# A change to a kernel

A Trainium2 kernel in Tile. Each change is traced through the code before it is run; then its result is given, and at the end why.

## The inputs

From the reference program:

~~~python
D_MODEL = 1024
BATCH = 1
SEQ = 512
DEPTH = 1
MIX_WIDTH = D_MODEL
RET_HEADS = 4
RET_DK = MIX_WIDTH // (2 * RET_HEADS)
RET_DV = MIX_WIDTH // (2 * RET_HEADS)
RET_WIDTH = RET_HEADS * RET_DV
RET_CHUNK = 128
DIFF_HEADS = 4
DIFF_DQK = MIX_WIDTH // (4 * DIFF_HEADS)
DIFF_DV = 2 * DIFF_DQK
DIFF_WIDTH = DIFF_HEADS * DIFF_DV
Q_BLOCK = 128
IN_SPLITS = [RET_HEADS * RET_DK, RET_HEADS * RET_DK, RET_WIDTH, RET_WIDTH,
             DIFF_HEADS * 2 * DIFF_DQK, DIFF_HEADS * 2 * DIFF_DQK, DIFF_WIDTH]
IN_COLS = sum(IN_SPLITS)
IN_OFFSETS = [int(o) for o in np.cumsum(IN_SPLITS)[:-1]]
PEER_HEADS = 8
PEER_TOPK = 16
N_KEYS = 128
N_EXPERTS = N_KEYS * N_KEYS
PEER_DQ = 256
PEER_TOKEN_BLOCK = 128
RMS_EPS = 1e-6
NEG_INF = -1e30
CHUNK = 64
EPS = 1e-6
N_HEADS_A = 8
N_KV_A = 2
HEAD_DIM = 64
ROT_DIM = HEAD_DIM // 4
ROPE_THETA = 500000.0
N_IDX_HEADS = 8
IDX_DIM = 32
IDX_ROT_DIM = IDX_DIM // 4
TOPK_MAX = 256
WIDTH_A = N_HEADS_A * HEAD_DIM
N_POOL_GROUPS = 4
def setup_inputs(seed=0):
    out = dict(first_inputs(seed))
    for name, value in second_inputs(seed + 1).items():
        if name != "x":
            out[name + "_2"] = value
    return out
def setup_inputs(seed=0):
    import zlib
    import numpy as np
    out = dict(_drawn_inputs(seed))
    spreads = {}
    factors = {'diff_lambda': 6.481,
     'diff_subln_g': 3.642,
     'norm_ffn_g': 3.312,
     'norm_g_2': 5.734,
     'merge_bias_2': 8.0,
     'q_norm_g_2': 8.0,
     'k_norm_g_2': 8.0}
    for name, (base, spread) in spreads.items():
        noise = np.random.default_rng([zlib.crc32(name.encode()), seed]).standard_normal(out[name].shape)
        drawn = base * np.exp(spread * noise) if base else spread * noise
        out[name] = __import__('jax').numpy.asarray(drawn.astype(out[name].dtype))
    for name, factor in factors.items():
        out[name] = (out[name] * factor).astype(out[name].dtype)
    return out
~~~

## The kernel

This version passes the check below. Parts that the changes do not touch are left out, as marked.

~~~python
from contextlib import ExitStack
import numpy as np
import concourse.bass as bass
import concourse.tile as tile
from concourse import mybir
F32 = mybir.dt.float32
F32R = mybir.dt.float32r
BF16 = mybir.dt.bfloat16
F16 = mybir.dt.float16
I32 = mybir.dt.int32
U32 = mybir.dt.uint32
AF = mybir.ActivationFunctionType
OP = mybir.AluOpType
AX = mybir.AxisListType
P = 128
D = 1024
T = 512
NT = T // P
EPS = 1e-6
NEG = -1e30
GONE = -3e38
TWO_PI = 2.0 * np.pi
LI = 0.8 - 0.6 * float(np.exp(-0.0))
def shape_constants():
# ... lines 25 to 36 left out
    parts["row"] = np.tile(np.arange(float(P)), (P, 1))
    half = r // 64
    parts["blk"] = np.where(half[None, :] <= half[:, None], 0.0, NEG)
    parts["iota"] = np.tile(np.arange(16.0), (P, 1))
    fa = np.float32(500000.0) ** (-np.arange(8, dtype=np.float32) / np.float32(8))
    fi = np.float32(500000.0) ** (-np.arange(4, dtype=np.float32) / np.float32(4))
    parts["freq"] = np.tile(np.concatenate([fa, fi]).astype(np.float32), (P, 1))
    cnt = np.stack([1.0 / np.minimum(np.arange(16) + 1, w) for w in (2, 4, 8, 16)])
    parts["icnt"] = np.tile(cnt.reshape(1, -1), (P, 1))
    at, out = {}, []
    n = 0
    for k, v in parts.items():
        v = np.asarray(v, np.float32)
        at[k] = (n, v.shape[1])
        n += v.shape[1]
        out.append(v)
    return np.ascontiguousarray(np.concatenate(out, axis=1)), at
def bcast_rows(ap, n):
    return bass.AP(tensor=ap.tensor, offset=ap.offset, ap=[[0, P], [1, n]])
class Net:
    def __init__(self, tc, ctx, a, const_at, dbg=None):
# ... lines 58 to 61 left out
        pool = lambda name, bufs=1, **k: ctx.enter_context(tc.tile_pool(name=name, bufs=bufs, **k))
# ... lines 63 to 66 left out
        self.ident = self.const(self.keep, "ident")
        self.xs, self.ei, self.gw, self.s = {}, {}, {}, {}
        self.xd = [self.dram.tile([P, D], F32, name=f"xd{t}") for t in range(NT)]
        self.xnd = {t: self.dram.tile([P, D], F32, name=f"xnd{t}") for t in GATHER}
        self.half = self.keep.tile([P, 16], F32, name="half")
        nc.gpsimd.memset(self.half, -0.5)
        self.picks, self.act = {}, {}
        self.turn = 0
        self.whole = True
        self.last = None
    def behind(self):
        return self.tc.issue_after(self.last.ins) if self.last else ExitStack()
    def load(self, pool, ts, src):
        for t in ts:
            xt = pool.tile([P, D], F32, name=f"x{t % 3}")
            self.nc.sync.dma_start(xt, src(t))
            self.xs[t] = xt
    def const(self, pool, name, **k):
        o, n = self.const_at[name]
        t = pool.tile([P, n], F32, name="c_" + name, **k)
        self.nc.sync.dma_start(t, self.a["consts"][:, o:o + n])
        return t
    def row(self, pool, ap, n, name, **k):
        t = pool.tile([P, n], F32, name=name, **k)
        self.nc.sync.dma_start(t, bcast_rows(ap, n))
        return t
    def show(self, name, ap, idx=None):
        if name in self.dbg:
            o = self.a["dbg_" + name]
            self.nc.sync.dma_start(o if idx is None else o[idx], ap)
    def acc(self):
        return self.ps.tile([P, 512], F32, name="acc", bufs=4)
    def sc(self):
        return self.ps.tile([P, 512], F32, name="sc", bufs=2)
    def sa(self, i):
        return self.acc() if i % 2 else self.sc()
    def tr(self):
        return self.ps.tile([P, 4, P], F32, name="tr", bufs=2)
    def split(self, hi, lo, src, eng=None):
        self.nc.scalar.activation(hi, src, AF.Copy)
        (eng or self.nc.vector).tensor_tensor(lo, src, hi.bitcast(F32), OP.subtract)
    def rstd(self, ss, n, width):
        nc = self.nc
        ms = self.wk.tile([P, 16], F32, name="ms", bufs=3)
        nc.vector.tensor_scalar(ms[:, :n], ss, 1.0 / width, EPS, op0=OP.mult, op1=OP.add)
        r = self.wk.tile([P, 16], F32, name="rstd", bufs=3)
        self.root = nc.gpsimd.tensor_tensor(r[:, :n], ms[:, :n], self.half[:, :n], OP.pow)
        return r
    def norm(self, out, x, g, scratch=None):
        nc = self.nc
        ss = self.wk.tile([P, 1], F32, name="ss", bufs=3)
        nc.scalar.activation(out if scratch is None else scratch, x, AF.Square, accum_out=ss)
        r = self.rstd(ss, 1, D)
        nc.vector.scalar_tensor_tensor(out, x, r[:, :1], g, op0=OP.mult, op1=OP.mult)
    def tsplit(self, hl, src, k0, i, bank=None, whole=None):
        nc = self.nc
        for j in range(0, src.shape[1] // P, 4):
# ... lines 124 to 127 left out
            if len(hl) == 1:
                nc.scalar.activation(hl[0][at], p, AF.Copy)
            else:
                self.split(hl[0][at], hl[1][at], p)
            if whole is not None:
                nc.scalar.activation(whole[:, j:j + 4, :], p, AF.Copy)
    def pair(self, n):
        if n == 1 and self.whole:
            if self.lone:
                return self.tp.tile([P, 8, P], F32, name="Tone"),
            return self.tp.tile([P, 8, P], F32, name="Thi", padded_shape=[P, 8, self.tpn * P]),
        hi = self.tp.tile([P, 8, n * P], F32R, name="Thi", padded_shape=[P, 8, self.tpn * P])
        lo = self.tp.tile([P, 8, n * P], F32R, name="Tlo", padded_shape=[P, 8, self.tpn * P])
        return hi, lo
    def weights(self, w, c0, n, nk, whole=False):
        nc = self.nc
        v = lambda b: b[:, :2 * n].rearrange("p (a n) -> p a n", a=2)
        for kk in range(0, nk, 2):
            self.turn += 1
            if whole and self.turn % 3:
                raw = v(self.ws.tile([P, D], F32R, name=("whi", "wlo")[self.turn % 3 - 1], bufs=3)).bitcast(F32)
            else:
                raw = v(self.ws.tile([P, D], F32, name="raw", bufs=self.nraw))
            self.loaded = nc.sync.dma_start(raw, w[kk * P:(kk + 2) * P, c0:c0 + n].rearrange("(a p) n -> p a n", p=P))
            parts = [raw]
            if not whole:
                parts = [v(self.ws.tile([P, D], F32R, name=x, bufs=3)) for x in ("whi", "wlo")]
                self.split(*parts, raw, nc.gpsimd if self.turn % self.lo_of[1] < self.lo_of[0] else None)
            for i in range(2):
                yield kk + i, [x[:, i, :] for x in parts]
    @staticmethod
    def passes(x, w):
        if len(x) == 1:
            return [(x[0], w[0])]
        return [(x[0], w[0]), (x[0], w[1]), (x[1], w[0])]
    def proj(self, hl, w, c0, n, nk, ntile, evac, k0=0):
        ps = [self.acc() for _ in range(ntile)]
        for k, parts in self.weights(w, c0, n, nk, len(hl) == 1):
            for i in range(ntile):
                ws = self.passes([x[:, k0 + k, i * P:(i + 1) * P] for x in hl], parts)
                for q, (x, y) in enumerate(ws):
                    self.nc.tensor.matmul(ps[i][:, :n], x, y, start=k == 0 and q == 0,
                                          stop=k == nk - 1 and q == len(ws) - 1)
        for i in range(ntile):
            evac(i, ps[i][:, :n])
    def projT(self, hl, w, c0, ntile, dst, scales, pool):
        nc = self.nc
        ncol = ntile * P
        if ntile == 1 and len(hl) == 2:
            def evac(i, p):
                t = pool.tile([P, 512], F32, name="once", bufs=OB, padded_shape=[P, 640])
                nc.scalar.activation(t, p, AF.Copy)
                q = self.tr()
                for c in range(4):
                    nc.tensor.transpose(q[:, c, :], t[:, c * P:(c + 1) * P], self.ident)
                if len(set(scales)) == 1:
                    nc.scalar.activation(dst, q, AF.Copy, scale=scales[0])
                else:
                    for c in range(4):
                        nc.scalar.activation(dst[:, c, :], q[:, c, :], AF.Copy, scale=scales[c])
            self.proj(hl, w, c0, 512, 8, 1, evac)
            return
        ps = [self.acc() for _ in range(4)]
        for k, parts in self.weights(w, c0, 512, 8, len(hl) == 1):
            for c in range(4):
                ws = self.passes([x[:, c * P:(c + 1) * P] for x in parts], [x[:, k, :] for x in hl])
                for q, (x, y) in enumerate(ws):
                    nc.tensor.matmul(ps[c][:, :ncol], x, y, start=k == 0 and q == 0, stop=k == 7 and q == len(ws) - 1)
        for c in range(4):
            nc.scalar.activation(dst[:, c, :], ps[c][:, :ncol], AF.Copy, scale=scales[c])
    def mixer_setup(self, pool):
        nc, a = self.nc, self.a
        self.b1 = pool
        self.rkT = pool.tile([P, 4, T], F32, name="rkT")
        self.dkT = pool.tile([P, 4, T], F32, name="dkT")
        self.rv = pool.tile([P, NT, 512], F32, name="rv")
        self.dv = pool.tile([P, NT, 512], F32, name="dv")
# ... lines 205 to 207 left out
        lam = pool.tile([P, 4], F32, name="lam")
        with self.tc.tile_pool(name="lp", bufs=1) as lpp:
            lp = self.row(lpp, a["diff_lambda"], 256, "lp")
            scr = lpp.tile([P, 64], F32, name="scr")
# ... lines 212 to 220 left out
    def masks(self):
        self.rmask, self.abias = self.const(self.b1, "ret"), self.const(self.b1, "ali")
    def mixer(self, ts):
# ... lines 224 to 229 left out
        hl = self.pair(n)
# ... lines 231 to 233 left out
        for i, t in enumerate(ts):
            h = self.hn.tile([P, D], F32, name="h")
            self.norm(h, self.xs[t], g)
            self.tsplit(hl, h, 0, i)
        if t0 == 0:
            self.masks()
        with tc.tile_pool(name="mq", bufs=1) as mq, tc.tile_pool(name="mw", bufs=2) as mw:
            dqT = mq.tile([P, 4, n * P], F32, name="dqT")
            mix = mq.tile([P, n, D], F32, name="mixed")
            def put(dst, i0=0, f=AF.Copy):
                return lambda i, p: nc.scalar.activation(dst[:, i0 + i, :], p, f)
            if t0:
                self.lo_of = LO2F
            self.projT(hl, w, 2560, n, self.dkT[:, :, cols], [1.0] * 4, self.hn)
            self.lead = self.loaded
            if t0 and LO2N == 1:
                self.lo_of = LO2
            self.proj(hl, w, 3072, 512, 8, n, put(self.dv, t0))
            if t0 and LO2N == 2:
                self.lo_of = LO2
            self.projT(hl, w, 2048, n, dqT, [64 ** -0.5 / s for s in slopes], mw)
            if MARK == 1: self.last = self.last or self.loaded
            soft, heads = {}, {}
            def front(i, t, h):
                w_ = (t + 1) * P
                pe = []
                sm = mw.tile([P, 2], F32, name="sm", bufs=DEEP + 2)
# ... lines 261 to 265 left out
                r = mw.tile([P, 3], F32, name="rc", bufs=DEEP + 2)
# ... lines 267 to 270 left out
            def back(i, t, h):
                if h == 0:
                    heads[0] = mw.tile([P, 512], F32, name="heads", bufs=1)
                e, r = soft.pop((i, h))
                aT = self.transposed(mw, e, t + 1)
                o = self.tr()[:, 0, :]
                for j in range(t + 1):
                    nc.tensor.matmul(o, aT[:, j, :], self.dv[:, j, h * P:(h + 1) * P], start=j == 0, stop=j == t)
                nc.scalar.activation(heads[0][:, h * P:(h + 1) * P], o, AF.Copy, scale=r)
                if h == 3:
                    self.headnorm(heads[0], lambda h: self.gs, mix[:, i, 512:1024])
# ... lines 282 to 284 left out
            qT = mq.tile([P, 4, n * P], F32, name="rqT")
            sg = mq.tile([P, n, 512], F32, name="sg")
# ... lines 287 to 294 left out
            for i, t in enumerate(ts):
# ... lines 296 to 298 left out
                for h in range(4):
# ... lines 300 to 303 left out
                    pt = mw.tile([P, w_], F32, name="PT", padded_shape=[P, T])
# ... lines 305 to 311 left out
            for c in (0, 512):
                def add(i, p):
                    x = self.xs[ts[i]][:, c:c + 512]
                    nc.vector.tensor_tensor(x, p, x, OP.add)
                self.proj(hl, self.a["w_out"][0], c, 512, 8, n, add)
            for t in ts:
                self.show("x1", self.xs[t], slice(t * P, (t + 1) * P))
    def expo(self, pool, s, bias, n, sm, name, scale=1.0, bufs=2):
        nc = self.nc
        e = pool.tile([P, n], F32, name=name, padded_shape=[P, T], bufs=bufs)
        mx = pool.tile([P, 1], F32, name="mx", bufs=4)
        nc.vector.tensor_tensor_reduce(e, s, bias, -scale, -GONE, OP.add, OP.min, accum_out=mx)
        nc.scalar.activation(e, e, AF.Exp, bias=mx, scale=-1.0, accum_out=sm)
        return e
    def transposed(self, pool, src, n):
        nc = self.nc
        p = self.tr()
        for j in range(n):
            nc.tensor.transpose(p[:, j, :], src[:, j * P:(j + 1) * P], self.ident)
        t = pool.tile([P, n, P], F32, name="aT", padded_shape=[P, 4, P])
        nc.scalar.activation(t, p[:, :n, :], AF.Copy)
        return t
    def headnorm(self, o, scale, dst):
        nc = self.nc
        ss = self.wk.tile([P, 4], F32, name="hss", bufs=3)
        for h in range(4):
            s = slice(h * P, (h + 1) * P)
            nc.scalar.activation(dst[:, s], o[:, s], AF.Square, accum_out=ss[:, h:h + 1])
        r = self.rstd(ss, 4, P)
        for h in range(4):
            s = slice(h * P, (h + 1) * P)
            nc.vector.scalar_tensor_tensor(dst[:, s], o[:, s], r[:, h:h + 1], scale(h), op0=OP.mult, op1=OP.mult)
    def top16(self, lists):
        nc = self.nc
        for r in (slice(0, 8), slice(8, 16)):
            for v, ix, src in lists:
                nc.vector.max(v[:, r], src)
            for v, ix, src in lists:
                nc.vector.max_index(ix[:, r], v[:, r], src)
            if r.start == 0:
                for v, ix, src in lists:
                    nc.vector.match_replace(src, v[:, r], src, GONE)
    def select_setup(self, pool):
        nc = self.nc
        iota = self.const(pool, "iota")
        self.iota = self.keep.tile([P, 16], BF16, name="iotab")
        nc.vector.tensor_copy(self.iota, iota)
        self.skT = pool.tile([P, 16, P], F32, name="skT")
        for j in range(0, 16, 4):
            sk = self.skT[:, j:j + 4, :]
            with self.tc.issue_after(self.lead.ins):
                nc.sync.dma_start(sk, self.a["peer_subkeys"][0, j // 2:j // 2 + 2].rearrange("h p k d -> k (h p) d"))
            p = self.tr()
# ... lines 365 to 367 left out
    def scores(self, ts, sp, sw):
        nc, a, tc = self.nc, self.a, self.tc
        n = len(ts)
        hl = self.pair(n)
        with self.behind():
            g = self.row(sw, a["norm_ffn_g"], D, "grow", bufs=1)
        for i, t in enumerate(ts):
            xn = sw.tile([P, D], F32, name="xnt")
            self.norm(xn, self.xs[t], g)
            o = DENSE.index(t) * P if t in DENSE else None
            self.tsplit(hl, xn, 0, i, whole=None if o is None else self.xw[:, :, o:o + P])
            if t in GATHER:
                nc.sync.dma_start(self.xnd[t], xn)
            nc.sync.dma_start(self.xd[t], self.xs[t])
        self.normed = self.root.ins
        for t in ts:
            st = sp.tile([P, 16, P], F32, name=f"s{t}", bufs=1)
            self.s[t] = st
        for b in range(4):
            qT = sw.tile([P, 4, n * P], F32, name="pqT")
            self.projT(hl, a["peer_wq"][0], b * 512, n, qT, [1.0] * 4, sw)
            for i, t in enumerate(ts):
# ... lines 390 to 393 left out
                nc.scalar.activation(self.s[t][:, 4 * b:4 * b + 4, :].rearrange("p a b -> p (a b)"), p, AF.Copy)
        return hl
    def select(self, t, sw, idx, parts=1):
        nc = self.nc
        n = 8 // parts
        flat = lambda x: x.rearrange("p a b -> p (a b)")
        dense = t not in GATHER
        eng = [nc.gpsimd if t and c in SPOOL else nc.vector for c in "abcdefgh"]
        if not dense:
            ei, gws = self.picks[t]
            self.ei[t], self.gw[t] = ei, flat(gws)
        for part in range(parts):
            h0 = part * n
            full, f3 = [P, n, 16, 16], [P, n, 16]
            v = sw.tile([P, n, 2, 16], F32, name="v")
            ix = sw.tile([P, n, 2, 16], U32, name="ix")
            self.top16([(v[:, h, q, :], ix[:, h, q, :], self.s[t][:, 2 * (h0 + h) + q, :])
                        for h in range(n) for q in range(2)])
            cand = sw.tile([P, n, 136], F32, name="cand", bufs=1)
# ... lines 413 to 417 left out
            cv = sw.tile(f3, F32, name="cv")
            ci = sw.tile(f3, U32, name="ci")
            self.top16([(cv[:, h, :], ci[:, h, :], cand[:, h]) for h in range(n)])
            ixb = sw.tile([P, n, 2, 16], BF16, name="ixb", bufs=1)
            eng[2].tensor_copy(ixb, ix)
            cu = sw.tile([P, 3, n, 16], U32, name="cu", bufs=1)
# ... lines 424 to 426 left out
            cf = sw.tile([P, 3, n, 16], F32, name="cf", bufs=1)
            nc.vector.tensor_copy(cf, cu)
            ab = sw.tile([P, 2, n, 16], BF16, name="ab", bufs=1)
            d = sw.tile(f3, F32, name="d", bufs=1)
# ... lines 431 to 434 left out
            fnd = sw.tile([P, 3, n, 16], F32, name="fnd", bufs=2)
            for q in range(2):
                oh = sw.tile(full, BF16, name="oh", bufs=1)
# ... lines 438 to 442 left out
                nc.vector.tensor_tensor(fnd[:, q], oh[:, :, :, 0], oh[:, :, :, 1], OP.add)
            gw = fnd[:, 2] if dense else gws[:, h0:h0 + n]
            sm = sw.tile([P, n], F32, name="gsm")
            eng[7].tensor_tensor(gw, cv, cv[:, :, 0:1].to_broadcast(f3), OP.subtract)
# ... lines 447 to 450 left out
            if not dense:
                nc.vector.scalar_tensor_tensor(ei[:, h0 * 16:(h0 + n) * 16], flat(fnd[:, 0]), 128.0, flat(fnd[:, 1]),
                                               op0=OP.mult, op1=OP.add)
        if dense:
            self.show("gw", flat(gw), slice(t * P, (t + 1) * P))
            p = self.wide()
            for j in range(3):
                self.picked = nc.tensor.transpose(p[:, j, :], flat(fnd[:, j]), self.ident).ins
            o = DENSE.index(t) * P
            nc.scalar.activation(idx[:, 0:2, o:o + P], p[:, 0:2, :], AF.Copy)
            nc.scalar.activation(self.gk[:, o:o + P], p[:, 2, :], AF.Copy)
    def room(self, t, pool):
        self.picks[t] = pool.tile([P, P], I32, name=f"ei{t}"), pool.tile([P, 8, 16], F32, name=f"gw{t}")
        self.act[t] = pool.tile([P, P], F32, name=f"act{t}")
    def gather(self, t, hold):
        nc, a = self.nc, self.a
        ei, gw = self.ei[t], self.gw[t]
        act = self.act[t]
        pause = self.normed if t == 0 else None
        xn = self.ga.tile([P, D], F32, name="gx", bufs=1)
        nc.sync.dma_start(xn, self.xnd[t])
        for k in range(P):
            r = self.fetch(a["peer_u"][0], ei, k, self.mark if k >= hold else pause if k >= PAUSE else None)
            nc.vector.scalar_tensor_tensor(r, r, 1.0, xn, op0=OP.mult, op1=OP.mult, accum_out=act[:, k:k + 1])
        nc.scalar.activation(act, act, AF.Gelu)
        nc.vector.tensor_tensor(act, act, gw, OP.mult)
        x = self.ga.tile([P, D], F32, name="gx", bufs=1)
        nc.sync.dma_start(x, self.xd[t])
        for k in range(P):
            r = self.fetch(a["peer_v"][0], ei, k, self.mark if P + k >= hold else pause)
            nc.vector.scalar_tensor_tensor(x, r, act[:, k:k + 1], x, op0=OP.mult, op1=OP.add)
        if t == GATHER[-1]:
            self.xs = {t: x}
        else:
            nc.sync.dma_start(self.xd[t], x)
    def fetch(self, src, ei, k, hold):
        r = self.ga.tile([P, D], F32, name="rows", bufs=ROWS)
        with self.tc.issue_after(hold) if hold else ExitStack():
            self.nc.gpsimd.indirect_dma_start(out=r, out_offset=None, in_=src,
                                              in_offset=bass.IndirectOffsetOnAxis(ap=ei[:, k:k + 1], axis=0))
        return r
    def spread(self, idx, sa, sb, gb):
        nc = self.nc
        full = [P, P, 4]
        cr = gb.tile([P, 4, P], F32, name="A", bufs=AB)[:, 0, :]
        o, _ = self.const_at["row"]
        nc.sync.dma_start(cr, self.a["consts"][:, o:o + P])
        row4 = gb.tile(full, F16, name="row4", bufs=1)
        nc.scalar.activation(row4, cr[:, :, None].to_broadcast(full), AF.Copy)
        for t in range(0, sa.shape[2], 4):
            p = self.acc()
            E1 = gb.tile(full, F16, name="E1", bufs=AB)
            E2 = gb.tile([P, 4, P], F32, name="E2", bufs=AB)
            A = gb.tile([P, 4, P], F32, name="A", bufs=AB)
            nc.vector.tensor_tensor(E1, row4, idx[:, 0, None, t:t + 4].to_broadcast(full), OP.is_equal)
            nc.vector.tensor_tensor(E2, row4.rearrange("p a t -> p t a"),
                                    idx[:, 1, t:t + 4, None].to_broadcast(E2.shape), OP.is_equal)
            for i in range(4):
                nc.scalar.activation(A[:, i, :], E1[:, :, i], AF.Copy, scale=self.gk[:, t + i:t + i + 1])
            for i in range(4):
                nc.tensor.matmul(p[:, i * P:(i + 1) * P], E2[:, i, :], A[:, i, :], start=True, stop=True)
            g = p.rearrange("p (t a) -> p a t", t=4)
            d = sa[:, :, t:t + 4]
            nc.vector.tensor_tensor(d, g[:, 0:EARLY, :], d, OP.mult)
            if t % 16:
                nc.vector.tensor_copy(sb[:, :, t:t + 4], g[:, EARLY:, :])
            else:
                nc.scalar.activation(sb[:, :, t:t + 4], g[:, EARLY:, :], AF.Copy)
            if t == HOLD:
                self.sb_last = sb[:, 0, t:t + 1]
                self.hold(gb)
    def wide(self):
        return self.ps.tile([P, 4, P], F32, name="acc", bufs=4)
    def up(self, e, hl, nt, dst, pool, half, bank=None):
        nc = self.nc
        u = self.st.tile([P, D], F32, name="raw", bufs=RAW)
        nc.sync.dma_start(u, self.a["peer_u"][0, e * P:(e + 1) * P, :])
        h = self.sc()
        for f in range(2):
            uT = [pool.tile([P, 4, P], x.dtype, name="uT", bufs=half) for x in hl]
            self.tsplit(uT, u[:, f * 512:(f + 1) * 512], 0, 0, bank)
            for k in range(4):
                ps = self.passes([x[:, k, :] for x in uT], [x[:, 4 * f + k, 0:nt] for x in hl])
                for q, (x, y) in enumerate(ps):
                    nc.tensor.matmul(h[:, :nt], x, y, start=f == k == q == 0, stop=f == 1 and k == 3 and q == len(ps) - 1)
        nc.scalar.activation(dst, h[:, :nt], AF.Gelu)
    def hold(self, gb):
        t = gb.tile([P, 1], F32, name="held")
        self.mark = self.nc.gpsimd.tensor_copy(t, self.sb_last).ins
    def early(self, e, hl, nt, wp, bufs, pool, half):
        w = wp.tile([P, nt], F32, name="w", bufs=bufs)
        self.up(e, hl, nt, w, pool, half)
        return w
    def dense(self, ts, hl, sa, sb, dn, ue):
        nc, a = self.nc, self.a
        n = len(ts)
        nt = n * P
        mm = nc.tensor.matmul
        slot = lambda e: sa[:, e, :] if e < EARLY else sb[:, e - EARLY, :]
        V = {}
        def vp(e):
            V[e] = dn.tile([P, D], F32, name="v", bufs=VB)
            nc.sync.dma_start(V[e], a["peer_v"][0, e * P:(e + 1) * P, :])
        def op(e):
            v, w = [V.pop(e)], [slot(e)]
            if e % MIX[1] < MIX[0]:
                for x in (v, w):
                    hl_ = [dn.tile(list(x[0].shape), F32R, name=f"h{x[0].shape[1]}", bufs=1),
                           dn.tile(list(x[0].shape), F32R, name=f"l{x[0].shape[1]}", bufs=1)]
                    self.split(*hl_, x[0])
                    x[:] = hl_
            for i in range(n):
                for c in range(2):
                    ps = self.passes([x[:, i * P:(i + 1) * P] for x in w], [x[:, c * 512:(c + 1) * 512] for x in v])
                    for q, (x, y) in enumerate(ps):
                        mm(o[i][c], x, y, start=e == q == 0, stop=e == P - 1 and q == len(ps) - 1)
        o = [[self.acc() for _ in range(2)] for _ in range(n)]
        for e in range(VB - 1):
            vp(e)
        done = first = EARLY + WX
        for e in range(P):
            if e + VB - 1 < P:
                vp(e + VB - 1)
            op(e)
            while done < P and done - first < (e + 1) * (P - first) / LASTUP:
                nc.vector.tensor_tensor(slot(done), slot(done), self.early(done, hl, nt, dn, 1, ue, HALFE), OP.mult)
                done += 1
        self.sums = dict(zip(ts, o))
    def after(self, t):
        nc = self.nc
        if t in self.xs:
            x = self.xs[t]
        else:
            x = self.hn.tile([P, D], F32, name="x2")
            nc.sync.dma_start(x, self.xd[t])
        for c, o in enumerate(self.sums.pop(t, ())):
            h = x[:, c * 512:(c + 1) * 512]
            nc.vector.tensor_tensor(h, o, h, OP.add)
        self.show("x2", x, slice(t * P, (t + 1) * P))
        return x
    def rope_tables(self, pool, keep):
        nc, a = self.nc, self.a
        pi = pool.tile([P, NT], I32, name="pi")
        nc.sync.dma_start(pi, a["positions_2"][0].rearrange("(n p) -> p n", p=P))
        freq = self.const(pool, "freq")
        pf = pool.tile([P, NT], F32, name="pf")
        nc.vector.tensor_copy(pf, pi)
        full = [P, NT, 12]
        ang = pool.tile(full, F32, name="ang")
        nc.vector.tensor_tensor(ang, pf[:, :, None].to_broadcast(full), freq[:, None, :].to_broadcast(full), OP.mult)
        k = pool.tile(full, F32, name="kk")
# ... lines 602 to 610 left out
        sin = keep.tile(full, F32, name="sin")
        cos = keep.tile(full, F32, name="cos")
# ... lines 613 to 620 left out
    def rope(self, pool, x, n, half, cos, sin):
        nc = self.nc
        f = [P, n, half]
        t1, t2 = x[:, :, 0:half], x[:, :, half:2 * half]
        c, s = cos[:, None, :].to_broadcast(f), sin[:, None, :].to_broadcast(f)
        w = pool.tile([P, 4, n, half], F32, name=f"rope{half}", bufs=1)
        nc.vector.tensor_tensor(w[:, 0], t1, c, OP.mult)
        nc.vector.tensor_tensor(w[:, 1], t2, s, OP.mult)
        nc.vector.tensor_tensor(w[:, 2], t1, s, OP.mult)
        nc.vector.tensor_tensor(w[:, 3], t2, c, OP.mult)
        nc.vector.tensor_tensor(t1, w[:, 0], w[:, 1], OP.subtract)
        nc.vector.tensor_tensor(t2, w[:, 2], w[:, 3], OP.add)
    def second_setup(self, pool):
        nc, a = self.nc, self.a
        self.gains = [self.row(self.hn, a[x], D, x, bufs=1) for x in ("final_norm_g", "norm_g_2")]
        self.psc = self.row(pool, a["pool_scale_2"], 512, "psc")
        gqk = pool.tile([P, 2, 64], F32, name="gqk")
        nc.sync.dma_start(gqk[:, 0], bcast_rows(a["q_norm_g_2"], 64))
        nc.sync.dma_start(gqk[:, 1], bcast_rows(a["k_norm_g_2"], 64))
        nc.vector.tensor_scalar(gqk[:, 0], gqk[:, 0], 64 ** -0.5, None, op0=OP.mult)
        self.gqk = gqk
        self.blk = self.const(pool, "blk")
        self.icnt = self.const(pool, "icnt")
        self.pw = pool.tile([P, 4, P], F32, name="pw")
        nc.sync.dma_start(self.pw, a["pool_w_2"][0].rearrange("g c d -> c g d"))
        self.kT = pool.tile([P, T], F32, name="kT2")
        self.kiT = pool.tile([P, T], F32, name="kiT")
        self.vn = pool.tile([P, NT, P], F32, name="vn")
        self.tail = pool.tile([P, 4, 16], F32, name="tail")
        nc.gpsimd.memset(self.tail, 0.0)
    def second(self, ts, bp, bw):
        nc, a = self.nc, self.a
# ... lines 653 to 656 left out
        hl = self.pair(n)
        g_fin, g_2 = self.gains
        G = bp.tile([P, n, 2 * D], F32, name="G", padded_shape=[P, GN, 2 * D])
        for i, t in enumerate(ts):
            x = self.after(t)
            h = G[:, i, 0:D] if i else self.hn.tile([P, D], F32, name="h2", bufs=1)
# ... lines 663 to 668 left out
        qk = bp.tile([P, n, 640], F32, name="qk", padded_shape=[P, GN, 640])
        qi = bp.tile([P, n, 296], F32, name="qi", padded_shape=[P, GN, 296])
        za = bp.tile([P, n, 512], F32, name="za", padded_shape=[P, GN, 512])
        zb = bp.tile([P, n, 512], F32, name="zb", padded_shape=[P, GN, 512])
        uT = bp.tile([P, 4, wide], F32, name="uT", padded_shape=[P, 4, 16 + GN * P])
        def put_q(i, p):
            nc.scalar.activation(qk[:, i, 0:512], p, AF.Copy)
        def put_kv(i, p):
            nc.scalar.activation(qk[:, i, 512:640], p[:, 0:128], AF.Copy)
            nc.vector.tensor_copy(self.vn[:, ts[i], :], p[:, 128:256])
            nc.vector.tensor_copy(qi[:, i, 0:20], p[:, 256:276])
        def put_qi(i, p):
            nc.scalar.activation(qi[:, i, 20:296], p, AF.Copy)
        self.proj(hl, w, 788, 276, 8, n, put_qi)
        self.proj(hl, w, 512, 276, 8, n, put_kv)
        qT = bp.tile([P, 4, ncol], F32, name="qT2", padded_shape=[P, 4, GN * P])
        qiT = bp.tile([P, 2, ncol], F32, name="qiT", padded_shape=[P, 2, GN * P])
        for i, t in enumerate(ts):
# ... lines 687 to 689 left out
            kr = bw.tile([P, 4, 32], F32, name="kr", bufs=1)
            nc.gpsimd.tensor_copy(kr, y[:, 8:9, :].to_broadcast([P, 4, 32]))
            p = self.tr()
            for c in range(2):
                nc.tensor.transpose(p[:, c, :], qi[:, i, c * P:(c + 1) * P], self.ident)
            nc.tensor.transpose(p[:, 2, :], kr.rearrange("p a d -> p (a d)"), self.ident)
            nc.scalar.activation(qiT[:, :, i * P:(i + 1) * P], p[:, 0:2, :], AF.Copy)
            nc.scalar.activation(self.kiT[:, t * P:(t + 1) * P], p[:, 2, :], AF.Copy)
        bm = self.index(ts, qiT, qi, bw)
        self.proj(hl, w, 0, 512, 8, n, put_q)
        for i, t in enumerate(ts):
            x = qk[:, i, :].rearrange("p (h d) -> p h d", d=64)
            sq = bw.tile([P, 10, 64], F32, name="once", bufs=OB)
            nc.vector.tensor_tensor(sq, x, x, OP.mult)
            ss = bw.tile([P, 10], F32, name="qss")
            nc.vector.tensor_reduce(ss, sq, AX.X, OP.add)
            r = self.rstd(ss, 10, 64)
            nc.vector.tensor_tensor(x, x, r[:, :10, None].to_broadcast([P, 10, 64]), OP.mult)
            nc.vector.tensor_tensor(x[:, 0:8], x[:, 0:8], self.gqk[:, 0, None, :].to_broadcast([P, 8, 64]), OP.mult)
            nc.vector.tensor_tensor(x[:, 8:10], x[:, 8:10], self.gqk[:, 1, None, :].to_broadcast([P, 2, 64]), OP.mult)
            self.rope(bw, x, 10, 8, self.cos[:, t, 0:8], self.sin[:, t, 0:8])
            xr = bw.tile([P, 4, 2, 64], F32, name="once", bufs=OB, padded_shape=[P, 5, 2, 64])
            nc.gpsimd.tensor_copy(xr, x[:, 0:8].rearrange("p (g c) d -> p c g d", g=2))
            p = self.tr()
            for c in range(4):
                nc.tensor.transpose(p[:, c, :], xr[:, c].rearrange("p g d -> p (g d)"), self.ident)
            nc.scalar.activation(qT[:, :, i * P:(i + 1) * P], p, AF.Copy)
            p = self.tr()
            nc.tensor.transpose(p[:, 0, :], qk[:, i, 512:640], self.ident)
            nc.scalar.activation(self.kT[:, t * P:(t + 1) * P], p[:, 0, :], AF.Copy)
        def put_za(i, p):
            nc.scalar.activation(za[:, i, :], p, AF.Silu)
        def put_zb(i, p):
            nc.scalar.activation(zb[:, i, :], p, AF.Silu)
            nc.gpsimd.tensor_tensor(zb[:, i, :], zb[:, i, :], self.psc, OP.mult)
        self.proj(hl, w, 1064, 512, 8, n, put_za)
        nc.vector.tensor_copy(uT[:, :, 0:16], self.tail)
        self.projT(hl, w, 1576, n, uT[:, :, 16:], [1.0] * 4, bw)
        nc.vector.tensor_copy(self.tail, uT[:, :, ncol:])
        self.proj(hl, w, 2088, 512, 8, n, put_zb)
        av = qk[:, :, 0:512]
        self.attend(ts, qT, bm, av, bw)
        for b in range(4):
            mb = self.row(bw, a["merge_bias_2"][0, b // 2, (b % 2) * 512:], 512, "once", bufs=OB, padded_shape=[P, 640])
            def put_g(i, p):
                d = G[:, i, b * 512:(b + 1) * 512]
                nc.vector.tensor_tensor(d, p, mb, OP.add)
                nc.scalar.activation(d, d, AF.Sigmoid)
            self.proj(hl, w, 2600 + b * 512, 512, 8, n, put_g)
        hl = self.pair(n)
        pl = self.pooled(uT, t0, ncol, bw)
        for i, t in enumerate(ts):
            p = self.acc()
            for c in range(4):
                nc.tensor.matmul(p[:, c * P:(c + 1) * P], pl[:, c, i * P:(i + 1) * P], self.pw[:, c, :], start=True, stop=True)
            bv = bw.tile([P, 512], F32, name="once", bufs=OB, padded_shape=[P, 640])
            nc.vector.tensor_tensor(bv, p, zb[:, i, :], OP.mult)
            self.show("b2", bv, slice(t * P, (t + 1) * P))
            self.tsplit(hl, bv, 4, i, self.wide)
        for c in (0, 512):
            def put_b(i, p):
                d = G[:, i, D + c:D + c + 512]
                nc.vector.tensor_tensor(d, p, d, OP.mult)
            self.proj(hl, a["w_branch_b_2"][0], c, 512, 4, n, put_b, k0=4)
        for i, t in enumerate(ts):
            nc.vector.tensor_tensor(av[:, i, :], av[:, i, :], za[:, i, :], OP.mult)
            self.show("a2", av[:, i, :], slice(t * P, (t + 1) * P))
            self.tsplit(hl, av[:, i, :], 0, i)
        for c in (0, 512):
            def put_a(i, p):
                d, o = G[:, i, c:c + 512], G[:, i, D + c:D + c + 512]
                nc.vector.tensor_tensor(d, p, d, OP.mult)
                nc.vector.tensor_tensor(d, o, d, OP.add)
            self.proj(hl, a["w_branch_a_2"][0], c, 512, 4, n, put_a)
        hl = self.pair(n)
        for i in range(n):
            self.tsplit(hl, G[:, i, 0:D], 0, i)
        for c in (0, 512):
            def put_o(i, p):
                o = bw.tile([P, 512], F32, name="once", bufs=OB, padded_shape=[P, 640])
                nc.sync.dma_start(o, self.xd[ts[i]][:, c:c + 512])
                nc.vector.tensor_tensor(o, p, o, OP.add)
                nc.sync.dma_start(a["out"][0, ts[i] * P:(ts[i] + 1) * P, c:c + 512], o)
            self.proj(hl, a["w_out_2"][0], c, 512, 8, n, put_o)
    @staticmethod
    def staged(steps, front, back):
        for k in range(len(steps) + DEEP):
            if k < len(steps):
                front(*steps[k])
            if k >= DEEP:
                back(*steps[k - DEEP])
    def index(self, ts, qiT, qi, pool):
        nc = self.nc
        sel = {}
        for i, t in enumerate(ts):
# ... lines 785 to 788 left out
            isc = pool.tile([P, n], F32, name="isc", padded_shape=[P, T])
            for h in range(8):
# ... lines 791 to 793 left out
                rl = pool.tile([P, n], F32, name="rl", padded_shape=[P, T])
                nc.scalar.activation(rl, s[:, :n], AF.Relu)
                if h == 0:
                    nc.vector.tensor_scalar(isc, rl, wi[:, 0:1], None, op0=OP.mult)
                else:
                    nc.vector.scalar_tensor_tensor(isc, rl, wi[:, h:h + 1], isc, op0=OP.mult, op1=OP.add)
            nc.vector.tensor_tensor(isc[:, n - P:n], isc[:, n - P:n], self.blk, OP.add)
            sel[t] = isc
        for _ in range(16):
            for isc in sel.values():
                m8 = pool.tile([P, 8], F32, name="m8", bufs=4)
                nc.vector.max(m8, isc)
                nc.vector.match_replace(isc, m8, isc, GONE)
        for isc in sel.values():
            nc.vector.tensor_scalar(isc, isc, GONE / 2, NEG, op0=OP.is_gt, op1=OP.mult)
        return {**sel, 0: self.blk}
    def attend(self, ts, qT, bm, av, pool):
        nc = self.nc
        sums, soft = {}, {}
        def front(i, t, h):
            n = (t + 1) * P
            if h == 0:
                sums[i] = pool.tile([P, 8], F32, name="asm")
            r = slice(64 * (h // 4), 64 * (h // 4) + 64)
            s = self.sc()
            nc.tensor.matmul(s[:, :n], qT[r, h % 4, i * P:(i + 1) * P], self.kT[r, :n], start=True, stop=True)
            sm = sums[i][:, h:h + 1]
            soft[i, h] = self.expo(pool, s[:, :n], bm[t][:, :n], n, sm, "pe", bufs=PEB)
            nc.vector.reciprocal(sm, sm)
        def back(i, t, h):
            eT = self.transposed(pool, soft.pop((i, h)), t + 1)
            o = self.tr()[:, 0, 0:64]
            for j in range(t + 1):
                nc.tensor.matmul(o, eT[:, j, :], self.vn[:, j, 64 * (h // 4):64 * (h // 4) + 64],
                                 start=j == 0, stop=j == t)
            nc.scalar.activation(av[:, i, h * 64:(h + 1) * 64], o, AF.Copy, scale=sums[i][:, h:h + 1])
        self.staged([(i, t, h) for i, t in enumerate(ts) for h in range(8)], front, back)
    def pooled(self, uT, t0, ncol, pool):
        nc = self.nc
        wide = 16 + ncol
        for c in range(4):
            u = uT[:, c, :]
            w = 2 << c
            cur, lead = u, 0
            for step in range(c + 1):
                sh = 1 << step
                nx = pool.tile([P, wide], F32, name="psum_", padded_shape=[P, 16 + GN * P])
                lead += sh
                nc.vector.tensor_tensor(nx[:, lead:], cur[:, lead:], cur[:, lead - sh:wide - sh], OP.add)
                cur = nx
            if t0 == 0:
                f = pool.tile([P, 16], F32, name="pfirst")
                nc.vector.tensor_tensor(f, cur[:, 16:32], self.icnt[:, c * 16:(c + 1) * 16], OP.mult)
                nc.vector.tensor_tensor(f, f, u[:, 16:32], OP.subtract)
            nc.vector.scalar_tensor_tensor(u[:, 16:], cur[:, 16:], 1.0 / w, u[:, 16:], op0=OP.mult, op1=OP.subtract)
            if t0 == 0:
                nc.vector.tensor_copy(u[:, 16:32], f)
        return uT[:, :, 16:]
ROWS = 4
RAW = 3
HALFE = 4
WX = 9
DEEP = 1
PEB = 2
P0B = 2
VB = 2
EARLY = 37
MIX = (1, 2)
LASTUP = 124
LO1 = (0, 1)
LO2 = (0, 1)
LO2F = (1, 2)
LO2N = 3
LO3 = (1, 1)
HOLD = 252
HOLDS = [168, 0]
AB = 3
DENSE = [1, 2]
GATHER = [0, 3]
WHOLE = True
OB = 2
SPOOL = "d"
WHOLE0 = True
PAUSE = 128
SP0 = 2
SP3 = 1
MARK = 4
GROUPS = [[0, 1, 2], [3]]
GN = max(len(g) for g in GROUPS)
def build(tc, a, const_at, dbg=None):
    with ExitStack() as ctx:
        n = Net(tc, ctx, a, const_at, dbg)
        pool = lambda name, bufs=1, **k: tc.tile_pool(name=name, bufs=bufs, **k)
        n.ga = ctx.enter_context(pool("ga", 2, side="right"))
        n.room(0, ctx.enter_context(pool("g0", side="right")))
        first(n, pool, ctx)
        n.tpn, n.nraw, n.whole, n.lone, n.lo_of = GN, 3, WHOLE, False, LO3
        with pool("tp2") as n.tp, pool("hn2", 2) as n.hn, pool("ws2") as n.ws, pool("b2") as b2, \
                pool("bp") as bp, pool("bw", 2) as bw:
            for t, hold in zip(GATHER, HOLDS):
                n.gather(t, hold)
            n.second_setup(b2)
            for ts in GROUPS:
                n.second(ts, bp, bw)
def first(n, pool, ctx):
    n.tpn, n.nraw = 3, 4
    n.whole, n.lone = WHOLE0, True
    nd = len(DENSE) * P
    with ExitStack() as right:
        with pool("xe") as n.xe, pool("tp1") as n.tp, pool("ws1") as n.ws, pool("sk") as sk:
            with pool("b1") as b1, pool("hn") as n.hn:
                n.mixer_setup(b1)
                n.lo_of = LO1
                n.mixer([0])
                n.select_setup(sk)
                with pool("sp") as sp, pool("se", 2) as se:
                    with pool("sw", 2) as sw:
                        n.scores([0], sp, sw)
                    n.select(0, se, None, SP0)
                n.lo_of = LO2
                n.mixer([1, 2, 3])
            g3 = ctx.enter_context(pool("g3", side="right"))
            n.room(3, g3)
            n.st = right.enter_context(pool("st", side="right"))
            picks = right.enter_context(ExitStack())
            ix = picks.enter_context(pool("idx", side="right"))
            idx = ix.tile([P, 2, nd], F16, name="idx")
            n.gk = ix.tile([P, nd], F32, name="gk")
            n.xw = ix.tile([P, 8, nd], F32, name="xw")
            keys = ExitStack()
            late = keys.enter_context(pool("late", side="right"))
            se = keys.enter_context(pool("se", side="right"))
            with pool("sw", 2) as sw:
                n.scores([1, 2, 3], late, sw)
            with pool("rt") as rt:
                n.rope_tables(rt, g3)
        with pool("ue") as ue, pool("sa") as sap:
            sa = sap.tile([P, EARLY, nd], F32, name="sa")
            for e in range(EARLY):
                n.up(e, [n.xw], nd, sa[:, e, :], ue, HALFE, n.wide if e % 2 else None)
            for t in DENSE + [3]:
                n.select(t, se, idx, SP3 if t == 3 else 1)
            keys.close()
            with pool("sb") as sbp:
                sb = sbp.tile([P, P - EARLY, nd], F32, name="sb")
                with pool("gb", 2) as gb:
                    with n.tc.issue_after(n.picked):
                        ahead = [n.early(EARLY + i, [n.xw], nd, gb, WX, ue, HALFE) for i in range(WX)]
                    n.spread(idx, sa, sb, gb)
                    for i, w in enumerate(ahead):
                        n.nc.vector.tensor_tensor(sb[:, i, :], sb[:, i, :], w, OP.mult)
                with pool("dx") as dx:
                    dh = [dx.tile([P, 8, nd], F32R, name=f"dh{i}") for i in range(2)]
                    n.split(*dh, n.xw)
                    picks.close()
                    with pool("dn", 2) as dn:
                        n.dense(DENSE, dh, sa, sb, dn, ue)
_INS = ["x", "norm_mix_g", "w_in", "diff_lambda", "diff_subln_g", "w_out", "norm_ffn_g", "peer_wq", "peer_subkeys",
        "peer_u", "peer_v", "final_norm_g", "positions_2", "norm_g_2", "w_in_2", "merge_bias_2", "q_norm_g_2",
        "k_norm_g_2", "pool_w_2", "pool_scale_2", "w_branch_a_2", "w_branch_b_2", "w_out_2"]
def kernel(**inputs):
    import concourse.bacc as _bacc
    from concourse.bass_utils import run_bass_kernel_spmd as _run
    nc = _bacc.Bacc("TRN2", target_bir_lowering=False, num_devices=1)
    consts, const_at = shape_constants()
    arrays, a = {}, {}
    for name in _INS:
        v = np.ascontiguousarray(inputs[name])
        arrays["in_" + name] = v
        a[name] = nc.dram_tensor("in_" + name, v.shape, mybir.dt.from_np(v.dtype), kind="ExternalInput").ap()
    arrays["consts"] = consts
    a["consts"] = nc.dram_tensor("consts", consts.shape, F32, kind="ExternalInput").ap()
    a["out"] = nc.dram_tensor("out", (1, T, D), F32, kind="ExternalOutput").ap()
    with tile.TileContext(nc, schedule_with_timeline_sim=True) as tc:
        build(tc, a, const_at)
    r = _run(nc, [arrays], core_ids=[0])
    return r.results[0]["out"]
~~~

## The check

Each version is built for the chip and then run in the instruction-level simulator with its race detector on. The run must end, and the outputs must be finite and agree with the reference within bounds. A version can fail by a data race, a semaphore race, a deadlock, NaN or inf, wrong values, a read of memory that it has not written, or a refusal by the build. The simulator fills memory that was never written with NaN and refuses most reads of bytes that still belong to an earlier tile. Tile gives a tile its slot at its first write; tiles of one tag take their slots in the order in which the code first writes them, while other ready work may be reordered; a deadlock over slots is found when the kernel is built.

## Change 1, to the kernel above

~~~diff
--- before.py
+++ after.py
@@ -477,6 +477,9 @@
         x = self.ga.tile([P, D], F32, name="gx", bufs=1)
         nc.sync.dma_start(x, self.xd[t])
         for k in range(P):
+            if t == GATHER[-1] and k == REST:
+                yield
+                hold, self.mark = 0, self.scaled
             r = self.fetch(a["peer_v"][0], ei, k, self.mark if P + k >= hold else pause)
             nc.vector.scalar_tensor_tensor(x, r, act[:, k:k + 1], x, op0=OP.mult, op1=OP.add)
         if t == GATHER[-1]:
@@ -533,10 +536,15 @@
                 ps = self.passes([x[:, k, :] for x in uT], [x[:, 4 * f + k, 0:nt] for x in hl])
                 for q, (x, y) in enumerate(ps):
                     nc.tensor.matmul(h[:, :nt], x, y, start=f == k == q == 0, stop=f == 1 and k == 3 and q == len(ps) - 1)
-        nc.scalar.activation(dst, h[:, :nt], AF.Gelu)
+        h = h[:, :nt]
+        nc.scalar.activation(h if dst is None else dst, h, AF.Gelu)
+        return h
     def hold(self, gb):
         t = gb.tile([P, 1], F32, name="held")
         self.mark = self.nc.gpsimd.tensor_copy(t, self.sb_last).ins
+    def link(self, e, hl, nt, dst, pool, half):
+        h = self.up(e, hl, nt, None, pool, half)
+        self.nc.vector.tensor_tensor(dst, dst, h, OP.mult)
     def early(self, e, hl, nt, wp, bufs, pool, half):
         w = wp.tile([P, nt], F32, name="w", bufs=bufs)
         self.up(e, hl, nt, w, pool, half)
@@ -567,7 +575,7 @@
         o = [[self.acc() for _ in range(2)] for _ in range(n)]
         for e in range(VB - 1):
             vp(e)
-        done = first = EARLY + WX
+        done = first = EARLY + WX + LINK
         for e in range(P):
             if e + VB - 1 < P:
                 vp(e + VB - 1)
@@ -721,7 +729,7 @@
             nc.scalar.activation(za[:, i, :], p, AF.Silu)
         def put_zb(i, p):
             nc.scalar.activation(zb[:, i, :], p, AF.Silu)
-            nc.gpsimd.tensor_tensor(zb[:, i, :], zb[:, i, :], self.psc, OP.mult)
+            self.scaled = nc.gpsimd.tensor_tensor(zb[:, i, :], zb[:, i, :], self.psc, OP.mult).ins
         self.proj(hl, w, 1064, 512, 8, n, put_za)
         nc.vector.tensor_copy(uT[:, :, 0:16], self.tail)
         self.projT(hl, w, 1576, n, uT[:, :, 16:], [1.0] * 4, bw)
@@ -729,6 +737,7 @@
         self.proj(hl, w, 2088, 512, 8, n, put_zb)
         av = qk[:, :, 0:512]
         self.attend(ts, qT, bm, av, bw)
+        next(self.rest, None)
         for b in range(4):
             mb = self.row(bw, a["merge_bias_2"][0, b // 2, (b % 2) * 512:], 512, "once", bufs=OB, padded_shape=[P, 640])
             def put_g(i, p):
@@ -853,6 +862,8 @@
 RAW = 3
 HALFE = 4
 WX = 9
+LINK = 0
+REST = 56
 DEEP = 1
 PEB = 2
 P0B = 2
@@ -891,7 +902,8 @@
         with pool("tp2") as n.tp, pool("hn2", 2) as n.hn, pool("ws2") as n.ws, pool("b2") as b2, \
                 pool("bp") as bp, pool("bw", 2) as bw:
             for t, hold in zip(GATHER, HOLDS):
-                n.gather(t, hold)
+                n.rest = n.gather(t, hold)
+                next(n.rest, None)
             n.second_setup(b2)
             for ts in GROUPS:
                 n.second(ts, bp, bw)
@@ -942,6 +954,8 @@
                     n.spread(idx, sa, sb, gb)
                     for i, w in enumerate(ahead):
                         n.nc.vector.tensor_tensor(sb[:, i, :], sb[:, i, :], w, OP.mult)
+                for e in range(EARLY + WX, EARLY + WX + LINK):
+                    n.link(e, [n.xw], nd, sb[:, e - EARLY, :], ue, HALFE)
                 with pool("dx") as dx:
                     dh = [dx.tile([P, 8, nd], F32R, name=f"dh{i}") for i in range(2)]
                     n.split(*dh, n.xw)
~~~

### Trace

**Step 1. Hunks, in the diff's order.**
- `gather`: inside the second loop, at `t == GATHER[-1] and k == REST`, a `yield` and then `hold, self.mark = 0, self.scaled`. This makes `gather` a generator. Tags `gx`, `rows`, and the attribute `self.xs` set at its end.
- `up`: `h` is sliced, the Gelu target may be `h` (PSUM tag `sc`), and `h` is returned.
- `link`: new; multiplies `dst` by PSUM `h`.
- `dense`: `done = first = EARLY + WX + LINK`.
- `put_zb`: records `self.scaled`.
- `second`: `next(self.rest, None)` after `attend`.
- Constants `LINK = 0`, `REST = 56`.
- `build`: creates the generator and runs `next` once per gathered tile.
- `first`: a loop of `LINK` trips over `link`.

**Step 2. Do the generators run at all, and how far?**
`n.rest = n.gather(t, hold)` alone executes nothing; `next(n.rest, None)` starts the body. For t = 0, `GATHER[-1]` is 3, so the `yield` is never reached. The whole body runs: 128 fetches of `peer_u`, Gelu, 128 fetches of `peer_v`, then the `else` branch stores `x` to `self.xd[0]`. StopIteration is absorbed by the default `None`. For t = 3, the first loop runs fully and the second runs k = 0 to 55. At k = 56 it yields. Not yet executed: 72 fetches and the tail `if t == GATHER[-1]: self.xs = {t: x}`.

**Step 3. The resume.**
`next(self.rest, None)` in `second([0, 1, 2])` resumes after `attend`. By then `self.proj(hl, w, 2088, ..., put_zb)` has run three times, so `self.scaled` is a GpSimd instruction already traced. `hold` becomes 0, so every remaining fetch takes `self.mark`, which is now `self.scaled`, and is queued behind it. The edge joins GpSimd to GpSimd and points backward in trace order. k = 56, 100 and 127 all fetch column k of `ei`, which lives in `g3`, open until the end. In `second([3])` a further `next` on the exhausted generator returns `None`. The fetch order is sound.

**Step 4. The `LINK` code.**
With `LINK = 0`, `range(46, 46)` is empty and `done` starts at 37 + 9 = 46 as before. `link` is never called, so `dst is None` never occurs. `up` writes the same Gelu to the same `dst`; its two callers ignore the returned `h`. Inert.

**Step 5. Who reads `self.xs` between the yield and the resume?**
`second` begins, for each t of `[0, 1, 2]`, with `x = self.after(t)`. `after` has `if t in self.xs: x = self.xs[t]`, and otherwise loads `self.xd[t]` into a fresh `x2` tile. Before the change, `self.xs = {t: x}` had run inside `gather(3)`, so only key 3 was present and tiles 0, 1, 2 took the `else` branch. Now that assignment sits behind the yield. What is in `self.xs` at that moment? `load` wrote `self.xs[t] = xt`, and the `mixer` and `scores` lines read `self.xs[t]` for t = 0 in the first call and 1, 2, 3 in the second. Among the printed lines nothing else deletes or rebinds the dictionary after `__init__`. Keys 0 to 3 are therefore all still present. Some of `mixer`, `scores` and `second` is left out; no clear appears in what is printed, and the passing code's replacement in `gather` is the only one visible.

**Step 6. What `after(0)` returns.**
The `load` tiles are named `x{t % 3}`: tiles 0 and 3 share tag `x0`, tile 1 has `x1`, tile 2 has `x2`. The call site of `load` and its pool argument are left out, but the pool opened for these is evidently `xe`, with `bufs` 1 by default. So `self.xs[0]` owned the single `x0` slot until tile 3 was loaded, and `xe` closed before `ue` and `sa` were opened. `after(0)` returns that old handle. `self.sums.pop(0, ())` gives nothing to add, and the following code in `second` uses x for the normalisation (lines 663 to 668 are left out). For t = 1 and 2, `nc.vector.tensor_tensor(h, o, h, OP.add)` reads and writes the old `x1` and `x2` tiles directly, which is printed.

**Step 7. What such late accesses do to slots.**
A tile's release depends on all of its accessors. The release of `xs[0]` now depends on the use in `second`. Tile 3's load in `mixer([1, 2, 3])` needs the same `x0` slot, so it waits for that release. The use in `second` writes a tile such as `h2` in pool `hn2`, opened after everything in `first` was closed, over space used by earlier left-side pools. Those hold tiles of the mixer and dense phases, whose work includes tile 3's group.

**Step 8. Does the cycle also follow from tiles 1 and 2?**
`after(1)` adds `o` from `self.sums`, the PSUM result of `dense`. So `x1` cannot be released before `dense` ends. `xe` was the first left-side pool of `first`, and `ue` and `sa`, opened once it is closed, reuse its base. `ue` holds the `uT` tiles that `up` writes, and `sa` takes 37 × 256 × 4 = 37,888 bytes per partition. Their first writes need `xe`'s bytes freed. `dense` reads `sa` through `slot(e)`. Thus `sa` or `ue` waits for `x1`, `x1` for the add in `after(1)`, the add for `dense`, and `dense` for `sa`: a closed loop on any schedule, given release after the last accessor. This does not depend on the hidden normalisation lines.

**Step 9. If the bytes were freed anyway.**
Then `after(0)` would read another tile's data, and even intact, the value lacks the expert sum stored in `self.xd[0]`. No reading of Step 5 leaves a correct output; only the kind differs. A builder objection to a tile of a closed pool is also conceivable.

**Step 10. Weighing.**
The resume edge and the `LINK` code are sound. The fault is the postponed `self.xs = {t: x}`, which lets `after` pick up tiles 0, 1, 2 of a closed pool. First met is the slot cycle of Steps 7 and 8, at build time; a foreign-data read ranks second. The forecast is a deadlock.

Verdict before the run: it deadlocks (chance of passing: 4 in 100).

### Result

The version deadlocked.

~~~text
DeadlockException: Deadlock detected!
Tile x0_1111 (needed by I-1112, InstDMACopy from kernel.py::82) is waiting for a slot of tag 'x0' (without tag= or offset=, a tile's tag is its name) of pool 'xe' (bufs=1); all of that tag's slots are held by x0_125.
Tile whi_1285 (needed by I-1287, InstActivation from kernel.py::106) is waiting for a slot of tag 'whi' (without tag= or offset=, a tile's tag is its name) of pool 'ws1' (bufs=3); all of that tag's slots are held by whi_1195, whi_1225, whi_1255.
Tile raw_1392 (needed by I-1393, InstDMACopy from kernel.py::151) is waiting for a slot of tag 'raw' (without tag= or offset=, a tile's tag is its name) of pool 'ws1' (bufs=4); all of that tag's slots are held by raw_1283, raw_1320, raw_1344, raw_1368.
If the tiles on a line above must be live at the same time, raise bufs= for their tag or give some of them another tag.
  line 981, in kernel: with tile.TileContext(nc, schedule_with_timeline_sim=True) as tc:
~~~

## Trying a fix

Step 5 found it, and Step 7 the slot: `x0_1111`, needed by I-1112, is tile 3's load; `x0_125` is tile 0's, kept in use by `after(0)` because `self.xs = {t: x}` sits behind the `yield`. The binding must precede the pause.

~~~diff
--- before.py
+++ after.py
@@ -477,4 +477,6 @@
         x = self.ga.tile([P, D], F32, name="gx", bufs=1)
         nc.sync.dma_start(x, self.xd[t])
+        if t == GATHER[-1]:
+            self.xs = {t: x}
         for k in range(P):
             if t == GATHER[-1] and k == REST:
@@ -483,7 +485,5 @@
             r = self.fetch(a["peer_v"][0], ei, k, self.mark if P + k >= hold else pause)
             nc.vector.scalar_tensor_tensor(x, r, act[:, k:k + 1], x, op0=OP.mult, op1=OP.add)
-        if t == GATHER[-1]:
-            self.xs = {t: x}
-        else:
+        if t != GATHER[-1]:
             nc.sync.dma_start(self.xd[t], x)
     def fetch(self, src, ei, k, hold):
~~~

With only key 3 in `self.xs` at the pause, `after` reloads tiles 0, 1 and 2 from `self.xd`, so no `xe` tile is used late. `after(3)` runs in the second group, after the resumed 72 fetches are traced, and reads the finished `x`. Against the original kernel, no tile or byte is added. The remaining risk is a fault hidden behind the first, in the edge to `self.scaled` or the later GpSimd order; both point backward in the trace. Chance of passing: 91 in 100.

The patched version passed the check.

The run confirms that binding `self.xs` ahead of the `yield` removes the deadlock and gives correct outputs; the patched version was not run on a chip. It cures the fault, adds no ordering and gives up no part of the change. `LINK` stays 0, so this run exercises no call of `link`. "The binding must precede the pause" is too strong: `n.xs = {}` before the gather loop in `build`, with the tail left alone, would also drop the old entries.

## Why change 1 failed

The deciding rule, release of a tile only after its last accessor, is Tile's, and the message supplies the slot count. A dictionary entry that later code still reads is enough to add such an accessor. In the original kernel the tail of `gather(3)` ran before any `second`, so the old handles were dropped before `after` could look them up.

On a chip. The build stops while the instructions are being ordered, so no program exists and nothing reaches a chip.

The trace in hindsight. The forecast was right. Step 5 decided it, by asking what `self.xs` holds between the yield and the resume; Step 7 named the very wait reported. Three details are wrong and do not touch the verdict. In Step 3 the call `self.proj(hl, w, 2088, ..., put_zb)` runs once for the group and it is `put_zb` that runs three times; in Step 7 not everything opened in `first` was closed, since `g3` stays open, as Step 3 says. In Step 9 "No reading of Step 5 leaves a correct output" claims too much: a clear of `self.xs` in the left-out lines, which Step 5 does not rule out, would have left the output correct.

Steps 5 to 7 rested in part on left-out lines and on a guess about the pool (`xe`, `bufs` 1); the message confirms pool and count. Step 8's second cycle, through `x1`, `sa` and `dense`, is not named by the message and was not shown; its 37 × 256 × 4 = 37,888 holds. Step 9's value fault, tile 0 without its expert sum, was not run; the patched version lacks it, since `after(0)` reloads `self.xd[0]`.

To carry over. When a function becomes a generator, list every assignment and every store left after the `yield`, and check which code running before the resume reads those names or that memory. A stale tile handle read there keeps its slot occupied and can block a later tile of the same tag.
